# A change to a kernel

A Trainium2 kernel in raw Bass. Each change is traced through the code before it is run; then its result is given, and at the end why.

## The inputs

From the reference program:

~~~python
D_MODEL = 1024
BATCH = 1
SEQ = 2048
DEPTH = 2
DEC_BATCH = 1
DEC_SEQ = 64
PAST_LEN = 2048
CHUNK = 64
HEAD_DIM = 64
QBLK = 128
BRANCH_W = D_MODEL // 2
H_A = BRANCH_W // HEAD_DIM
A_BACK_CHUNKS = 8
A_WINDOW = A_BACK_CHUNKS * CHUNK
A_REL_CLIP = 128
H_B = BRANCH_W // HEAD_DIM
FORGET_BIAS_INIT = 4.0
H_C = BRANCH_W // HEAD_DIM
KV_C = max(1, H_C // 4)
C_WINDOW = 128
C_BACK_CHUNKS = C_WINDOW // CHUNK
H_D = BRANCH_W // HEAD_DIM
H_IDX = 4
D_IDX = 64
TOPK_MAX = 256
NUM_BUCKETS = 32
T5_MAX_DISTANCE = 128
NORM_EPS = 1e-6
NEG_INF = -1e30
N_AB = DEPTH - DEPTH // 2
N_CD = DEPTH // 2
D_A = H_A * HEAD_DIM
D_B = H_B * HEAD_DIM
D_C = H_C * HEAD_DIM
D_D = H_D * HEAD_DIM
D_MIX = D_A + D_B
AB_SIZES = (D_A, D_A, D_A, D_A, D_B, D_B, D_B, D_B, H_B)
CD_SIZES = (D_C, KV_C * HEAD_DIM, KV_C * HEAD_DIM, D_C, D_D, HEAD_DIM, HEAD_DIM, H_IDX * D_IDX, D_IDX, H_IDX, D_D)
P_AB = sum(AB_SIZES)
P_CD = sum(CD_SIZES)
kernel_name = 'hybrid_chunk_stream_encoder_step'
~~~

The reference program's inputs, by name, type and shape:

~~~text
x_prompt: float32 [1, 2048, 1024]
x_sample: float32 [1, 64, 1024]
cache_a_k: float32 [1, 1, 512, 8, 64]
cache_a_v: float32 [1, 1, 512, 8, 64]
cache_b_k: float32 [1, 1, 2048, 8, 64]
cache_b_v: float32 [1, 1, 2048, 8, 64]
cache_b_logf: float32 [1, 1, 2048, 8]
cache_c_k: float32 [1, 1, 128, 2, 64]
cache_c_v: float32 [1, 1, 128, 2, 64]
cache_d_k: float32 [1, 1, 2048, 64]
cache_d_v: float32 [1, 1, 2048, 64]
cache_d_idx: float32 [1, 1, 2048, 64]
norm_g: float32 [2, 1024]
w_in_ab: float32 [1, 1024, 4104]
b_forget: float32 [1, 8]
a_rel_table: float32 [1, 257, 8]
w_out_ab: float32 [1, 1024, 1024]
w_in_cd: float32 [1, 1024, 2756]
sinks_c: float32 [1, 8]
w_out_cd: float32 [1, 1024, 1024]
t5_table: float32 [32, 16]
final_g: float32 [1024]
~~~

## The kernel

This version passes the check below. Parts that the changes do not touch are left out, as marked.

~~~python
import numpy as np
import concourse.bass as bass
from concourse import mybir
from contextlib import ExitStack
F32 = mybir.dt.float32
BF16 = mybir.dt.bfloat16
F32R = mybir.dt.float32r
I32 = mybir.dt.int32
ALU = mybir.AluOpType
ACT = mybir.ActivationFunctionType
AX = mybir.AxisListType
P = 128
# ... lines 13 to 17 left out
ROWS = NB * P
HD = 64
# ... lines 20 to 61 left out
    def sem(name):
        sems.append(nc.alloc_semaphore(f"{prefix}_{name}"))
        return sems[-1]
    return sb, ps, sem
class BiasTiles:
# ... lines 67 to 130 left out
    def keep(self, dve, n):
# ... lines 132 to 137 left out
        elif k == 1:
# ... lines 139 to 142 left out
def first_norm(nc, d, h_hi, h_lo):
    with ExitStack() as st:
        sb, ps, sem = allocate(nc, st, "norm1")
# ... lines 146 to 155 left out
        ident = sb("ident", [P, P])
        pT = [ps(f"pT{k}") for k in range(4)]
        consts, squared, varied, rooted, scaled, fixed, turned, kept, rounded, split = (sem(n) for n in (
            "consts", "squared", "varied", "rooted", "scaled", "fixed", "turned", "kept", "rounded", "split"))
# ... lines 160 to 165 left out
        with nc.Block() as block:
            @block.sync
            def _(sp):
                tiles.load(sp)
                sp.dma_start(g[:], d.g1).then_inc(consts, 16)
                sp.dma_start(ident[:], d.ident).then_inc(consts, 16)
# ... lines 172 to 195 left out
            def _(pool):
                nc.gpsimd.memset(expo[:], -0.5).then_inc(fixed, 1)
                pool.wait_ge(fixed, 1)
                for b in range(NB):
# ... lines 200 to 202 left out
                    nc.gpsimd.tensor_tensor(x[b % NX][:], x[b % NX][:], rstd[:, b:b + 1].broadcast_to([P, D]), ALU.mult
                                            ).then_inc(scaled, 1)
            @block.tensor
            def _(pe):
                pe.wait_ge(consts, 32)
                for b in range(NB):
                    pe.wait_ge(scaled, b + 1)
                    for q in range(G):
# ... lines 211 to 213 left out
                        for k in range(CHUNK_TILES):
                            f = (q * CHUNK_TILES + k) * P
                            last = nc.tensor.transpose(pT[u % 4][:, k * P:(k + 1) * P], x[b % NX][:, f:f + P], ident[:])
# ... lines 217 to 220 left out
            def _(dve):
                def variance(b):
                    dve.wait_ge(squared, b + 1)
                    nc.vector.tensor_scalar(var[:, b:b + 1], ss[:, b:b + 1], 1.0 / D, EPS, ALU.mult, ALU.add
# ... lines 225 to 233 left out
                for b in range(NB):
# ... lines 235 to 238 left out
                    for q in range(G):
# ... lines 240 to 242 left out
                        nc.vector.tensor_tensor(h[b % 2][:, ks, :],
                                                pT[u % 4][:].rearrange("p (k n) -> p k n", k=CHUNK_TILES),
                                                g[:, ks].unsqueeze(2).broadcast_to([P, CHUNK_TILES, P]),
                                                ALU.mult).then_inc(kept, 1)
# ... lines 247 to 313 left out
def project_semaphores(sem, banks=2):
# ... lines 315 to 317 left out
def project_ab(nc, d, h_hi, h_lo):
    GW = BANK // 2
    PASSES, GROUPS = 2, 4 * HALF // GW
    with ExitStack() as st:
        sb, ps, sem = allocate(nc, st, "ab")
# ... lines 323 to 399 left out
        with nc.Block() as block:
# ... lines 401 to 479 left out
            def _(dve):
# ... lines 481 to 489 left out
                nc.vector.scalar_tensor_tensor(az[:], z[:], -1.0, z[:], ALU.mult, ALU.max).then_inc(chain, 1)
# ... lines 491 to 500 left out
HEADS = 8
# ... lines 502 to 504 left out
class KeyPlan:
    def __init__(self, caches):
# ... lines 507 to 511 left out
        for h, (kind, n_cache) in enumerate(zip(self.kinds, self.n_cache)):
            for first in range(0, NB, GROUP):
# ... lines 514 to 527 left out
                elif kind == "B":
                    pieces = [(t, max(0, t - first), GROUP - max(0, t - first)) for t in range(first + GROUP)]
                elif first == 0:
# ... lines 531 to 592 left out
def attention_by_keys(nc, d, caches, q_src, k_src, v_src, ck_src, cv_src, out_dst):
    plan = KeyPlan(caches)
    NH, kinds, n_cache, WIDEST = 2 * HEADS, plan.kinds, plan.n_cache, max(caches.values())
# ... lines 596 to 598 left out
    AUX = HD + 4
    VW = HD + 1
    with ExitStack() as st:
        sb, ps, sem = allocate(nc, st, "attAB")
        pair = range(2)
        ident = sb("ident", [P, P])
# ... lines 605 to 612 left out
        q_b = [sb(f"q_b{j}", [AUX, ROWS], F32R) for j in pair]
        k_a = [sb(f"k_a{j}", [P, ROWS], F32R) for j in pair]
        k_b = [sb(f"k_b{j}", [AUX, ROWS], F32R) for j in pair]
        c_a = [sb(f"c_a{j}", [P, WIDEST * P], F32R) for j in pair]
        c_b = [sb(f"c_b{j}", [AUX, WIDEST * P], F32R) for j in pair]
        v = [sb(f"v{j}", [P, NB, VW]) for j in pair]
        v_c = [sb(f"v_c{j}", [P, WIDEST, VW]) for j in pair]
        only_q = sb("only_q", [AUX, 1])
        shown = sb("shown", [AUX, 1])
        ident_r = sb("ident_r", [P, P], F32R)
        NPT = 4
        pt = [sb(f"pt{k}", [P, BANK]) for k in range(NPT)]
        mx = [sb(f"mx{k}", [P, GROUP, 8]) for k in pair]
        nm = [sb(f"nm{k}", [P, GROUP, 1]) for k in pair]
        shift = [sb(f"shift{k}", [P, GROUP, FORGET], F32R) for k in pair]
        o_t = [sb(f"o_t{k}", [VW, BANK]) for k in pair]
        rs = [sb(f"rs{k}", [P, GROUP, 1]) for k in pair]
        o = [sb(f"o{k}", [P, NB, PAIR]) for k in pair]
        p_s = [ps(f"p_s{k}") for k in pair]
        p_t = [ps(f"p_t{k}") for k in range(3)]
        p_o = [ps(f"p_o{k}") for k in pair]
        p_x = ps("p_x")
        raw_in = [sem(f"raw_in{k}") for k in pair]
        forget_in = [sem(f"forget_in{k}") for k in pair]
        v_in = [sem(f"v_in{k}") for k in pair]
        (consts, fixed, ident_kept, rounded, copied, q_split, k_split, scored, s_free, negated, shifted, t_done, exped, valued, o_kept,
         turned, inverted, o_out, o_stored) = (sem(n) for n in (
            "consts", "fixed", "ident_kept", "rounded", "q_copied", "q_split", "k_split", "scored", "s_free", "negated", "shifted", "t_done",
            "exped", "valued", "o_kept", "turned", "inverted", "o_out", "o_stored"))
# ... lines 642 to 650 stand in the diff
            m = ITEMS * h + n
            if n == 2:
                sp.wait_ge(k_split, 2 * h + 1)
            elif n == 1 and h:
                sp.wait_ge(k_split, 2 * h)
            elif h:
                sp.wait_ge(q_split, h)
            src = (k_src, q_src, ck_src)[n](h)
            for half in (slice(0, HD), slice(HD, P)):
                if n == 2:
                    dst = raw[m % 2][half, 0:n_cache[h] * P]
                else:
                    dst = raw[m % 2][half, :].rearrange("p (r c) -> p r c", c=BANK)
                sp.dma_start(dst, src).then_inc(raw_in[m % 2], 16)
        def forget_loads(sp, h):
            j = h % 2
            sp.wait_ge(valued, plan.last_of_head[h - 2] + 1)
            g = h - HEADS
            for dst, src in ((k_b[j][FORGET:AUX, 0:SEQ], d.nf[0, :, g, 0:SEQ]),
                             (k_b[j][FORGET:AUX, SEQ:ROWS], d.nf[1, :, g, SEQ:ROWS]),
                             (c_b[j][FORGET:AUX, :], d.nf[1, :, g, 0:SEQ])):
# ... lines 672 to 675 left out
                sp.wait_ge(s_free, plan.max_of[plan.units_of[h - 2][-1]][-1] + 1)
                sp.wait_ge(bias_turned, 2 * (h - 1))
            sp.dma_start(bias[j][:], d.bias_a[h]).then_inc(bias_in[j], 16)
        def value_loads(pool, h):
            j = h % 2
            if h >= 2:
                pool.wait_ge(valued, plan.last_of_head[h - 2] + 1)
            prompt, own = v_src(h)
            pool.dma_start(v[j][:, 0:LAST, 0:HD], prompt).then_inc(v_in[j], 16)
            pool.dma_start(v[j][:, LAST, 0:HD], own).then_inc(v_in[j], 16)
            pool.dma_start(v_c[j][:, 0:n_cache[h], 0:HD], cv_src(h)).then_inc(v_in[j], 16)
        def store(sp, p):
            sp.wait_ge(o_out, (2 * p + 2) * (NU // NH))
            sp.dma_start(out_dst(p), o[p % 2][:]).then_inc(o_stored, 16)
        def round_item(act, h, n):
            j, m = h % 2, ITEMS * h + n
            act.wait_ge(raw_in[m % 2], 32 * (m // 2 + 1))
            if h >= 2:
                act.wait_ge(valued, plan.last_of_head[h - 2] + 1)
            hi, w, scale = ((k_a, ROWS, 1.0), (q_a, ROWS, HD ** -0.5), (c_a, n_cache[h] * P, 1.0))[n]
# ... lines 696 to 701 stand in the diff
            dve.wait_ge(copied, h + 1)
            nc.vector.scalar_tensor_tensor(q_a[j][HD:P, :], raw[m % 2][HD:P, 0:ROWS], HD ** -0.5,
                                           q_a[j][HD:P, :].bitcast(F32), ALU.mult, ALU.subtract).then_inc(q_split, 1)
        def split_keys(pool, h, n):
            j, m = h % 2, ITEMS * h + n
            pool.wait_ge(rounded, m + 1)
            hi, lo, w = ((k_a, k_b, ROWS), None, (c_a, c_b, n_cache[h] * P))[n]
            nc.gpsimd.tensor_tensor(lo[j][0:HD, 0:w], raw[m % 2][0:HD, 0:w], hi[j][0:HD, 0:w].bitcast(F32), ALU.subtract
                                    ).then_inc(k_split, 1)
        def kind_of(c):
            return kinds[plan.units[plan.chunks[c][0]][0]]
        def bank_free(pe, g):
            if g >= 2:
                last = plan.order[g - 2]
                if isinstance(last, int):
                    pe.wait_ge(s_free, last + 1)
                elif last[0] == "row":
                    pe.wait_ge(row_kept, last[1] + 1)
                else:
                    pe.wait_ge(bias_kept, 2 * last[1] + last[2] + 1)
        with nc.Block() as block:
# ... lines 723 to 733 stand in the diff
                        if n == 1 and kinds[h] == "B":
                            forget_loads(sp, h)
                    if h % 2 == 1 and h >= 3:
                        store(sp, h // 2 - 1)
                store(sp, NH // 2 - 1)
                sp.wait_ge(o_stored, 16 * (NH // 2))
            @block.gpsimd
            def _(pool):
                for h in range(NH):
                    value_loads(pool, h)
                    split_keys(pool, h, 0)
                    split_keys(pool, h, 2)
                    if kinds[h] == "A":
                        j = h % 2
                        pool.wait_ge(bias_kept, 2 * h + 2)
                        at = BAND + 1
                        while at < len(BIAS_ORDER):
                            n = 1
                            while at + n < len(BIAS_ORDER) and BIAS_ORDER[at + n] == BIAS_ORDER[at] + n:
                                n += 1
                            first = BIAS_ORDER[at]
                            done = nc.gpsimd.tensor_copy(bias_t[j][:, at * P:(at + n) * P], bias_t[j][:, first * P:(first + n) * P])
                            at += n
                        done.then_inc(bias_laid, 1)
            @block.tensor
            def _(pe):
                def operands(h, b, t):
                    j = h % 2
                    if b < LAST or t == n_cache[h]:
                        k0 = t if b < LAST else LAST
                        return k_a[j], k_b[j], slice(k0 * P, (k0 + 1) * P)
                    return c_a[j], c_b[j], slice(t * P, (t + 1) * P)
                def maximum(m):
                    u, i, _, a, n = plan.maxima[m]
                    h, blocks = plan.units[u]
                    j, b, g = h % 2, blocks[i], plan.use[m]
# ... lines 770 to 775 stand in the diff
                            pe.wait_ge(forget_in[j], 16 * 3 * ((h - HEADS) // 2 + 1))
                    if b == LAST and a == 0:
                        pe.wait_ge(k_split, 2 * h + 2)
                    bank_free(pe, g)
                    tiles = b + 1 if b < LAST else n_cache[h] + 1
                    rows = slice(b * P, (b + 1) * P)
                    if b < LAST:
                        parts = [(0, k_a[j], k_b[j], a, n)]
                    else:
                        old = min(n, n_cache[h] - a)
                        parts = [(0, c_a[j], c_b[j], a, old)] if old > 0 else []
                        if a + n > n_cache[h]:
                            parts.append((n - 1, k_a[j], k_b[j], LAST, 1))
                    diagonal = kinds[h] == "B" and a + n == tiles
                    for x, (at, hi, lo, k0, w) in enumerate(parts):
                        out, ks = p_s[g % 2][:, at * P:(at + w) * P], slice(k0 * P, (k0 + w) * P)
                        nc.tensor.matmul(out, q_a[j][:, rows], hi[:, ks], start=(x == 0), stop=False)
                        done = nc.tensor.matmul(out, q_b[j][:, rows], lo[:, ks], start=False,
                                                stop=(x + 1 == len(parts) and not diagonal))
                    if diagonal:
                        done = nc.tensor.matmul(p_s[g % 2][:, (n - 1) * P:n * P], identb[:], tri[:], start=False, stop=True)
                    done.then_inc(scored, 1)
                def shift_row(u):
# ... lines 799 to 801 left out
                    for i in range(len(blocks)):
                        done = nc.tensor.matmul(p_s[g % 2][0:FORGET, i * P:(i + 1) * P], shift[u % 2][:, i, :], ident_r[:],
                                                start=(i == 0), stop=(i + 1 == len(blocks)))
                    done.then_inc(row_turned, 1)
                def turn_bias(h):
                    j = h % 2
                    pe.wait_ge(bias_in[j], 16 * (h // 2 + 1))
                    for x, offsets in enumerate((range(0, 4), range(4, 5))):
                        g = plan.use["bias", h, x]
                        bank_free(pe, g)
                        for n, o in enumerate(offsets):
                            done = nc.tensor.transpose(p_s[g % 2][:, n * P:(n + 1) * P],
                                                       bias[j][:, (BAND - o) * P:(BAND - o + 1) * P], ident[:])
                        done.then_inc(bias_turned, 1)
                def scores(c):
# ... lines 817 to 823 left out
                    for x, (t, i0, n, at) in enumerate(pieces):
# ... lines 825 to 829 left out
                        done = nc.tensor.matmul(out, lo[:, ks], q_b[j][:, cols], start=False,
# ... lines 831 to 835 left out
                def values(c):
                    u, pieces = plan.chunks[c]
                    h, blocks = plan.units[u]
                    j = h % 2
                    if c == plan.chunks_of[u][0] and u >= 2:
                        pe.wait_ge(o_kept, u - 1)
                    if c == plan.first_of_head[h]:
                        pe.wait_ge(v_in[j], 16 * 3 * (h // 2 + 1))
                    pe.wait_ge(exped, c + 1)
                    for x, (t, i0, n, at) in enumerate(pieces):
                        if blocks[0] < LAST:
                            left = v[j][:, t, :]
                        else:
                            left = v_c[j][:, t, :] if t < n_cache[h] else v[j][:, LAST, :]
                        end = c == plan.chunks_of[u][-1] and x + 1 == len(pieces)
                        done = nc.tensor.matmul(p_o[u % 2][0:VW, i0 * P:(i0 + n) * P], left, pt[c % NPT][:, at * P:(at + n) * P],
                                                start=(c == plan.chunks_of[u][0] and x == 0), stop=end)
                    done.then_inc(valued, 1)
                def turn(u):
                    pe.wait_ge(o_kept, u + 1)
                    if u >= 1:
                        pe.wait_ge(o_out, u)
                    for i in range(len(plan.units[u][1])):
# ... lines 859 to 867 stand in the diff
                    if n:
                        shift_row(u - 1)
                shift_row(plan.early[-1])
                scores(0)
                scores(1)
                for c in range(NT):
                    if c + 2 < NT:
                        scores(c + 2)
                    for m in plan.max_at[c]:
                        maximum(m)
                    for u in plan.rows_at[c]:
                        shift_row(u)
                    for h in plan.bias_at[c]:
                        turn_bias(h)
                    values(c)
                    for u in plan.turn_at[c]:
                        turn(u)
                for u in plan.turn_at[NT] + plan.turn_at[NT + 1]:
                    turn(u)
            @block.scalar
            def _(act):
                def exponent(c):
                    w = plan.width[c]
                    act.wait_ge(t_done if kind_of(c) == "B" else t_biased, c + 1)
                    if c >= NPT:
                        act.wait_ge(valued, c - NPT + 1)
                    src = p_t[c % 3] if kind_of(c) == "B" else s_t[c % NST]
                    nc.scalar.activation(pt[c % NPT][:, 0:w], src[:, 0:w], ACT.Exp).then_inc(exped, 1)
                def keep_row(u):
                    h, blocks = plan.units[u]
                    g = plan.use["row", u]
                    w = len(blocks) * P
                    act.wait_ge(row_turned, u + 1)
                    nc.scalar.activation(q_b[h % 2][SHIFT:FORGET, blocks[0] * P:blocks[0] * P + w],
                                         p_s[g % 2][SHIFT:FORGET, 0:w], ACT.Copy).then_inc(row_kept, 1)
                def keep(u):
                    w = len(plan.units[u][1]) * P
                    act.wait_ge(valued, plan.chunks_of[u][-1] + 1)
# ... lines 906 to 911 stand in the diff
                    keep_row(u)
                for c in range(NT):
                    exponent(c)
                    for u in plan.rows_at[c]:
                        keep_row(u)
                    if c >= 1 and plan.chunks[c - 1][0] != plan.chunks[c][0]:
                        keep(plan.chunks[c - 1][0])
                    if c in places:
                        round_item(act, *places[c])
                keep(NU - 1)
            @block.vector
            def _(dve):
                def reduce(m):
                    u, i, nth, a, n = plan.maxima[m]
                    g = plan.use[m]
                    dve.wait_ge(scored, m + 1)
                    out, src = mx[u % 2][:, i, nth:nth + 1], p_s[g % 2][:, 0:n * P]
                    h, blocks = plan.units[u]
                    if kinds[h] == "B":
                        nc.vector.tensor_reduce(out, src, AX.X, ALU.max).then_inc(s_free, 1)
                    else:
                        b = blocks[i]
                        col = (a - b + BAND if b < LAST else a) * P
                        if m >= 2:
                            dve.wait_ge(s_free, m - 1)
                        if m == plan.max_of[plan.units_of[h][0]][0]:
                            dve.wait_ge(bias_in[h % 2], 16 * (h // 2 + 1))
                        nc.vector.tensor_tensor_reduce(
                            out=junk[m % 2][:, 0:n * P], in0=src, in1=bias[h % 2][:, col:col + n * P], scale=1.0, scalar=LOWEST,
                            op0=ALU.add, op1=ALU.max, accum_out=out).then_inc(s_free, 1)
                def negate(u):
                    n = len(plan.units[u][1])
                    nths = plan.maxima[plan.max_of[u][-1]][2] + 1
                    hi, lo = (shift[u % 2][:, 0:n, SHIFT + x:SHIFT + x + 1] for x in range(2))
                    dve.wait_ge(s_free, plan.max_of[u][-1] + 1)
                    nc.vector.tensor_reduce(nm[u % 2][:, 0:n, :], mx[u % 2][:, 0:n, 0:nths], AX.X, ALU.max, negate=True
                                            ).then_inc(negated, 1)
                    dve.wait_ge(negated, 2 * u + 1)
                    if u >= 2:
                        dve.wait_ge(row_turned, u - 1)
# ... lines 952 to 957 stand in the diff
                        g = plan.use["bias", h, x]
                        if h >= 2:
                            dve.wait_ge(bias_laid, h - 1)
                        dve.wait_ge(bias_turned, 2 * h + x + 1)
                        nc.vector.tensor_copy(bias_t[j][:, x * BANK:x * BANK + w], p_s[g % 2][:, 0:w]).then_inc(bias_kept, 1)
                def add_bias(c):
                    h = plan.units[plan.chunks[c][0]][0]
                    if c == plan.first_of_head[h]:
                        dve.wait_ge(bias_laid, h + 1)
                    if c >= NST:
                        dve.wait_ge(exped, c - NST + 1)
                    dve.wait_ge(t_done, c + 1)
                    for at, n, x in plan.bias_runs(c):
                        done = nc.vector.tensor_tensor(s_t[c % NST][:, at * P:(at + n) * P], p_t[c % 3][:, at * P:(at + n) * P],
                                                       bias_t[h % 2][:, x * P:(x + n) * P], ALU.add)
                    done.then_inc(t_biased, 1)
                def output(u):
                    h, blocks = plan.units[u]
                    n, p = len(blocks), h // 2
                    view = p_x[:].rearrange("p (i c) -> p i c", c=P)
                    dve.wait_ge(turned, u + 1)
                    nc.vector.reciprocal(rs[u % 2][:, 0:n, :], view[:, 0:n, HD:VW]).then_inc(inverted, 1)
                    dve.wait_ge(inverted, u + 1)
                    if u % (2 * NU // NH) == 0 and p >= 2:
                        dve.wait_ge(o_stored, 16 * (p - 1))
# ... lines 983 to 1008 stand in the diff
                    for m in plan.max_of[u]:
                        reduce(m)
                    negate(u)
                add_bias(0)
                add_bias(1)
# ... lines 1014 to 1019 stand in the diff
                            negate(plan.maxima[m][0])
                    for h in plan.bias_at[c]:
                        keep_bias(h)
                    for u in plan.turn_at[c]:
                        output(u)
                    if c in places and places[c][1] == 1:
                        split_queries(dve, places[c][0])
                for u in plan.turn_at[NT] + plan.turn_at[NT + 1]:
                    output(u)
BLOCK_ORDER = list(range(NB))
NQ, MOST = 3, 2
class BlockPlan:
    def __init__(self, kind, n_cache):
        self.n_cache = n_cache
        self.block = BLOCK_ORDER if kind == "D" else list(range(NB))
        self.units = [(p, x) for p in range(NB) for x in range(2)]
        self.parts, self.parts_of = [], []
        self.fills, self.fills_of = [], []
        self.chunks, self.chunks_of = [], []
# ... lines 1039 to 1118 left out
def attention_by_blocks(nc, d, kind, q_first, key_srcs, out_dst):
# ... lines 1120 to 1122 left out
    NK = {"C": 2, "D": 1}[kind]
    SHIFT = HD
    AUX = HD + 2
    VW = HD + 1
    NRAW, NPT, NST, NMASK, NES = 4, 4, 3, 3, 8
    with ExitStack() as st:
        sb, ps, sem = allocate(nc, st, "att" + kind)
        pair, kvs = range(2), range(NK)
        ident = sb("ident", [P, P])
        ident_r = sb("ident_r", [P, P], F32R)
        raw = [sb(f"raw{k}", [P, RC * BANK]) for k in pair]
        k_a = [sb(f"k_a{g}", [P, ROWS], F32R) for g in kvs]
        k_b = [sb(f"k_b{g}", [AUX, ROWS], F32R) for g in kvs]
        c_a = [sb(f"c_a{g}", [P, n_cache * P], F32R) for g in kvs]
        c_b = [sb(f"c_b{g}", [AUX, n_cache * P], F32R) for g in kvs]
        v = [sb(f"v{g}", [P, NB, VW]) for g in kvs]
        v_c = [sb(f"v_c{g}", [P, n_cache, VW]) for g in kvs]
        q_raw = [sb(f"q_raw{k}", [P, HEADS, P]) for k in range(NRAW)]
        q_a = [sb(f"q_a{k}", [P, HEADS, P], F32R) for k in range(NQ)]
        q_b = [sb(f"q_b{k}", [AUX, HEADS, P], F32R) for k in range(NQ)]
        only_q = sb("only_q", [AUX, 1])
# ... lines 1144 to 1150 left out
        shift = [sb(f"shift{k}", [P, GROUP, AUX], F32R) for k in pair]
        o_t = [sb(f"o_t{k}", [VW, BANK]) for k in pair]
# ... lines 1153 to 1169 left out
        (consts, fixed, ident_kept, bias_turned, bias_kept, key_rounded, key_split, v_in, q_rounded, q_copied, q_split,
         mask_turned, mask_kept, near_q, near_k, scored, part_done, negated, shifted, row_turned, row_kept, t_done, t_biased,
         exped, valued, o_kept, turned, inverted, o_out, sink_less, sink_out, sinks_set) = (sem(n) for n in (
            "consts", "fixed", "ident_kept", "bias_turned", "bias_kept", "key_rounded", "key_split", "v_in", "q_rounded",
# ... lines 1174 to 1181 left out
        FIXED = 4 * NK + 2 + 2
# ... lines 1183 to 1186 left out
        def key_loads(sp, m):
            g, n = items[m]
            if m >= 2:
                sp.wait_ge(key_split, m - 1)
            own, cached = key_srcs(g)[0:2]
            for half in (slice(0, HD), slice(HD, P)):
                if n == 1:
                    sp.dma_start(raw[m % 2][half, 0:n_cache * P], cached).then_inc(raw_in[m % 2], 16)
                else:
                    sp.dma_start(raw[m % 2][half, :].rearrange("p (r c) -> p r c", c=BANK), own).then_inc(raw_in[m % 2], 16)
        def query_loads(sp, b):
            c = plan.block[b]
            if b >= NRAW:
                sp.wait_ge(q_split, b - NRAW + 1)
            for half in (slice(0, HD), slice(HD, P)):
                for odd in range(2):
                    src = d.qg2[q_first:q_first + TUNITS].rearrange("(c r) p n -> r p c n", r=RC)[
                        c // CHUNK_TILES, odd * HD:(odd + 1) * HD, :, c % CHUNK_TILES * P:(c % CHUNK_TILES + 1) * P]
                    dst = q_raw[b % NRAW][half].rearrange("p (c o) n -> p c o n", o=2)[:, :, odd, :]
                    sp.dma_start(dst, src).then_inc(q_in[b % NRAW], 16)
# ... lines 1207 to 1213 left out
            src = d.adm2[:, (1 - c) * P:2 * P] if c < FIRST_SEL else d.select[c, :, 0:w]
            sp.dma_start(msk[b % NMASK][:, 0:w], src).then_inc(mask_in[b % NMASK], 16)
        def store(sp, b):
            sp.wait_ge(o_out, 2 * b + 2)
            sp.dma_start(out_dst(plan.block[b]), o[b % 2][:]).then_inc(o_stored[b % 2], 16)
        def value_loads(pool, g):
            prompt, own, cached = key_srcs(g)[2:]
            pool.dma_start(v[g][:, 0:LAST, 0:HD], prompt).then_inc(v_in, 16)
            pool.dma_start(v[g][:, LAST, 0:HD], own).then_inc(v_in, 16)
            pool.dma_start(v_c[g][:, :, 0:HD], cached).then_inc(v_in, 16)
        def bank_free(pe, g):
            if g >= 3:
                last = plan.order[g - 3]
                if last[0] == "fill":
                    pe.wait_ge(part_done, plan.last_part[last[1]] + 1)
                elif last[0] == "row":
                    pe.wait_ge(row_kept, last[1] + 1)
                else:
                    pe.wait_ge(mask_kept, plan.masks_before[last[1]] + last[2] + 1)
        with nc.Block() as block:
# ... lines 1234 to 1250 stand in the diff
                    query_loads(sp, b)
                for b in range(2, NB):
                    if b + NRAW - 3 < NB:
                        query_loads(sp, b + NRAW - 3)
                    if kind == "D" and b + 1 < NB:
                        mask_loads(sp, b + 1)
                    if b >= 3:
                        store(sp, b - 3)
                for b in range(NB - 3, NB):
                    store(sp, b)
                sp.wait_ge(o_stored[0], 16 * (LAST // 2 + 1))
                sp.wait_ge(o_stored[1], 16 * (LAST // 2))
            @block.gpsimd
            def _(pool):
                def prepare(b):
                    s = b % NQ
                    pool.wait_ge(q_rounded, b + 1)
                    nc.gpsimd.tensor_scalar(q_b[s][:], q_a[s][0:AUX].bitcast(F32), only_q[:, 0:1], None, ALU.mult
                                            ).then_inc(q_copied, 1)
                    if kind == "D":
# ... lines 1271 to 1288 left out
                pool.wait_ge(fixed, FIXED)
# ... lines 1290 to 1318 left out
            def _(pe):
                def operands(x, p, t):
                    g, b = group(x), plan.block[p]
                    if b < LAST or t == n_cache:
                        k0 = t if b < LAST else LAST
                        return k_a[g], k_b[g], k0
                    return c_a[g], c_b[g], t
                def turn_bias():
                    for n in range(4):
                        bank = (p_t + p_o)[n]
                        for y in range(4):
                            h = n % 2 * 4 + y
                            col = (1 - n // 2) * P
                            done = nc.tensor.transpose(bank[:, y * P:(y + 1) * P], bias[:, h, col:col + P], ident[:])
                        done.then_inc(bias_turned, 1)
# ... lines 1334 to 1343 left out
                def fill(f):
# ... lines 1345 to 1361 left out
                    for y, (i, a, n, at) in enumerate(runs):
# ... lines 1363 to 1366 left out
                        done = nc.tensor.matmul(out, q_b[s][:, h, :], lo[:, ks], start=False, stop=(y + 1 == len(runs)))
                    done.then_inc(scored, 1)
                def shift_row(u):
# ... lines 1370 to 1372 left out
                    for i in range(GROUP):
                        done = nc.tensor.matmul(p_s[g % 3][0:AUX, i * P:(i + 1) * P], shift[u % 2][:, i, :], ident_r[:],
                                                start=(i == 0), stop=(i + 1 == GROUP))
                    done.then_inc(row_turned, 1)
                def scores(c):
# ... lines 1378 to 1384 left out
                    elif c >= 2:
# ... lines 1386 to 1390 left out
                    done = nc.tensor.matmul(out, lo[:, ks], q_b[s][:, hs, :], start=False, stop=plan.by_dve[c])
# ... lines 1392 to 1396 left out
                def values(c):
# ... lines 1398 to 1408 left out
                    else:
                        left = v_c[g][:, t, :] if t < n_cache else v[g][:, LAST, :]
                    nc.tensor.matmul(p_o[u % 2][0:VW, :], left, pt[c % NPT][:], start=(c == first), stop=(c == last)
                                     ).then_inc(valued, 1)
                def turn(u):
# ... lines 1414 to 1416 left out
                    for i in range(GROUP):
                        done = nc.tensor.transpose(p_x[:, i * P:i * P + VW], o_t[u % 2][:, i * P:(i + 1) * P], ident[0:VW, 0:VW])
                    done.then_inc(turned, 1)
                pe.wait_ge(consts, N_CONST)
                pe.wait_ge(fixed, FIXED)
                pe.wait_ge(ident_kept, 1)
                turn_bias()
# ... lines 1424 to 1450 left out
            def _(act):
# ... lines 1452 to 1469 left out
                def keep_row(u):
                    b, x = plan.units[u]
                    g = plan.use["row", u]
                    act.wait_ge(row_turned, u + 1)
                    nc.scalar.activation(q_b[b % NQ][SHIFT:AUX, x * GROUP:(x + 1) * GROUP, :],
                                         p_s[g % 3][SHIFT:AUX, :].rearrange("p (h n) -> p h n", n=P), ACT.Copy).then_inc(row_kept, 1)
                def exp_sinks(u):
                    act.wait_ge(sink_less, u + 1)
                    if u >= NES:
                        act.wait_ge(o_out, u - NES + 1)
                    nc.scalar.activation(e_sink[u % NES][:], sunk[u % 2][:], ACT.Exp).then_inc(sink_out, 1)
                def exponent(c):
                    if plan.by_dve[c]:
                        act.wait_ge(t_biased, plan.biased[c])
                    else:
                        act.wait_ge(t_done, c + 1)
                    if c >= NPT:
                        act.wait_ge(valued, c - NPT + 1)
                    src = s_t[plan.biased[c] % NST] if plan.by_dve[c] else p_t[c % 2]
                    nc.scalar.activation(pt[c % NPT][:], src[:], ACT.Exp).then_inc(exped, 1)
                def keep(u):
                    act.wait_ge(valued, plan.chunks_of[u][-1] + 1)
# ... lines 1492 to 1497 stand in the diff
                    round_queries(b)
                for m in range(1, len(items)):
                    round_keys(m)
                for b in plan.early_blocks:
                    for k in range(plan.masks_before[b + 1] - plan.masks_before[b]):
                        keep_mask(b, k)
                for u in plan.early:
                    keep_row(u)
                    if kind == "C":
                        exp_sinks(u)
                for c in range(NT):
                    exponent(c)
                    for u in plan.rows_at[c]:
                        keep_row(u)
                        if kind == "C":
                            exp_sinks(u)
                    for b in plan.blocks_at[c]:
                        round_queries(b)
                    for b, k in plan.masks_at[c]:
                        keep_mask(b, k)
# ... lines 1518 to 1521 left out
            def _(dve):
                def split_keys(m):
                    g, n = items[m]
                    hi, lo, w = ((k_a, k_b, ROWS), (c_a, c_b, n_cache * P))[n]
# ... lines 1526 to 1528 left out
                def split_queries(b):
                    s = b % NQ
                    dve.wait_ge(q_copied, b + 1)
                    nc.vector.scalar_tensor_tensor(q_a[s][HD:P], q_raw[b % NRAW][HD:P], HD ** -0.5, q_a[s][HD:P].bitcast(F32),
                                                   ALU.mult, ALU.subtract).then_inc(q_split, 1)
# ... lines 1534 to 1539 left out
                def reduce(f):
# ... lines 1541 to 1544 left out
                    for m in parts:
# ... lines 1546 to 1551 left out
                        elif is_near:
# ... lines 1553 to 1576 left out
                def add_bias(c):
# ... lines 1578 to 1586 left out
                    elif n < 2:
# ... lines 1588 to 1594 left out
                def output(u):
# ... lines 1596 to 1598 left out
                    sums = view[:, :, HD:VW]
# ... lines 1600 to 1608 left out
                    nc.vector.tensor_tensor(o[b % 2][:, x * GROUP * HD:(x + 1) * GROUP * HD].rearrange("p (h c) -> p h c", c=HD),
                                            view[:, :, 0:HD], rs[u % 2][:].broadcast_to([P, GROUP, HD]), ALU.mult).then_inc(o_out, 1)
                for g in kvs:
                    for tile, first in ((k_b, HD), (c_b, HD)):
                        nc.vector.memset(tile[g][first:AUX, :].bitcast(F32), 1.0).then_inc(fixed, 1)
                    nc.vector.memset(v[g][:, :, HD:VW], 1.0).then_inc(fixed, 1)
                    nc.vector.memset(v_c[g][:, :, HD:VW], 1.0).then_inc(fixed, 1)
# ... lines 1616 to 1618 left out
                nc.vector.memset(only_q[HD:AUX, :], 0.0).then_inc(fixed, 1)
                dve.wait_ge(fixed, FIXED)
                dve.wait_ge(consts, N_CONST)
                nc.vector.tensor_copy(ident_r[:], ident[:]).then_inc(ident_kept, 1)
# ... lines 1623 to 1653 left out
def mix_out(nc, d, tag, o_dram, gate_of, w_dram, x_dram, g_dram, hT, rows_dram):
    final = hT is None
    with ExitStack() as st:
        sb, ps, sem = allocate(nc, st, tag)
        W_hi, W_lo = sb("W_hi", [P, KT, D], F32R), sb("W_lo", [P, KT, D], F32R)
        ident = sb("ident", [P, P])
        g = sb("g", [P, D] if final else [P, KT])
        expo = sb("expo", [P, 1])
        pair = range(2)
# ... lines 1663 to 1679 left out
        consts, fixed, passed_sp = sem("consts"), sem("fixed"), sem("passed_sp")
# ... lines 1681 to 1711 left out
        with nc.Block() as block:
            @block.sync
            def _(sp):
                sp.dma_start(ident[:], d.ident).then_inc(consts, 16)
# ... lines 1716 to 1776 left out
            def _(pool):
                nc.gpsimd.memset(expo[:], -0.5).then_inc(fixed, 1)
                pool.wait_ge(fixed, 1)
                def gate(n, s):
                    pool.wait_ge(sig[s], n + 1)
                    pool.wait_ge(rows_in[s], n * 48 + 48)
                    nc.gpsimd.tensor_tensor(gt[s][:], gt[s][:], sg[s][:], ALU.mult).then_inc(gated[s], 1)
                    pool.wait_ge(gated[s], n + 1)
                    nc.gpsimd.tensor_tensor(o[s][:], o[s][:], gt[s][:], ALU.mult).then_inc(mixed[s], 1)
# ... lines 1786 to 1796 left out
            def _(pe):
                pe.wait_ge(consts, 32)
                def lead(n, s):
# ... lines 1800 to 1802 left out
                    for q in range(G):
                        for k in range(CHUNK_TILES):
                            f = (q * CHUNK_TILES + k) * P
                            last = nc.tensor.transpose(pM[q][:, k * P:(k + 1) * P], o[s][:, f:f + P], ident[:])
# ... lines 1807 to 1819 left out
                def turn_normed(n, s):
# ... lines 1821 to 1823 left out
                    for q in range(G):
                        for k in range(CHUNK_TILES):
                            f = (q * CHUNK_TILES + k) * P
                            last = nc.tensor.transpose(pH[q][:, k * P:(k + 1) * P], xn[s][:, f:f + P], ident[:])
# ... lines 1828 to 1836 left out
            def _(dve):
# ... lines 1838 to 1848 left out
                def keep_normed(n, s):
                    for q in range(G):
                        dve.wait_ge(h_turned[s], n * G + q + 1)
                        ks = slice(q * CHUNK_TILES, (q + 1) * CHUNK_TILES)
                        nc.vector.tensor_tensor(hT[:, ks, bass.ds((n * 2 + s) * P, P)],
                                                pH[q][:].rearrange("p (k n) -> p k n", k=CHUNK_TILES),
                                                g[:, ks].unsqueeze(2).broadcast_to([P, CHUNK_TILES, P]),
                                                ALU.mult).then_inc(h_kept[s], 1)
                def trail(n, s):
# ... lines 1858 to 1864 left out
                    nc.vector.tensor_scalar(var[s][:], ss[s][:], 1.0 / D, EPS, ALU.mult, ALU.add).then_inc(varied[s], 1)
                    if final:
                        dve.wait_ge(normed[s], n + 1)
                        nc.vector.tensor_tensor(xn[s][:], xn[s][:], g[:], ALU.mult).then_inc(h_kept[s], 1)
                    elif not is_first(n, s):
# ... lines 1870 to 1875 left out
        sb, ps, sem = allocate(nc, st, "ix")
# ... lines 1877 to 1893 left out
def index_scores(nc, d, sc):
    with ExitStack() as st:
        sb, ps, sem = allocate(nc, st, "is")
# ... lines 1897 to 1922 left out
        with nc.Block() as block:
# ... lines 1924 to 1991 left out
            def _(dve):
# ... lines 1993 to 2007 left out
                for u, (n, h, a, w, end) in enumerate(units):
# ... lines 2009 to 2017 left out
                    if h == 0:
                        nc.vector.tensor_scalar(dst, rl[u % 3][:, 0:w * P], weight, None, ALU.mult).then_inc(summed, 1)
                    else:
                        dve.wait_ge(summed, place[(n, h - 1, a)] + 1)
                        nc.vector.scalar_tensor_tensor(dst, rl[u % 3][:, 0:w * P], weight, dst, ALU.mult, ALU.add
# ... lines 2023 to 2027 left out
def top_k(nc, d, sc, sem, sb):
# ... lines 2029 to 2046 left out
    fixed, equal, ranked, roomed, gated, greater, chosen, outed, sent = (sem(n) for n in (
        "fixed", "equal", "ranked", "roomed", "gated", "greater", "chosen", "outed", "sent"))
# ... lines 2049 to 2106 left out
    def masks(dve):
# ... lines 2108 to 2120 left out
        for k in range(N_SIGN):
# ... lines 2122 to 2124 left out
            nc.vector.tensor_scalar(junk[0][:, 0:w], sc[n][:], T[:, n:n + 1], -LOWEST, ALU.is_le, ALU.mult
# ... lines 2126 to 2141 left out
        nc.vector.tensor_scalar(left[:], kept[:], -1.0, TOPK + 0.5, ALU.mult, ALU.add).then_inc(fixed, 1)
# ... lines 2143 to 2149 left out
        for n, w in enumerate(widths):
# ... lines 2151 to 2163 left out
            nc.vector.tensor_tensor(gate[:, 0:w], junk[n % 2][:, 0:w], gate[:, 0:w], ALU.mult).then_inc(chosen, 1)
# ... lines 2165 to 2184 left out
        sb, ps, sem = allocate(nc, st, "cd")
# ... lines 2186 to 2316 left out
def kernel(**inputs):
# ... lines 2318 to 2365 left out
    give("ident", _np.eye(P, dtype=_np.float32))
# ... lines 2367 to 2419 left out
~~~

## The check

Each version is built for the chip and then run in the instruction-level simulator with its race detector on. The run must end, and the outputs must be finite and agree with the reference within bounds. A version can fail by a data race, a semaphore race, a deadlock, NaN or inf, wrong values, a read of memory that it has not written, or a refusal by the build. The simulator fills memory that was never written with NaN and refuses most reads of bytes that still belong to an earlier tile. The race detector takes semaphore waits and drains, with what follows from them, as order. Queue order serves between TensorE's matmuls and transposes, except in the row-tile case below; on another engine it does not order a compute instruction's write after an earlier compute instruction's read, whatever the distance. It also counts as data races, when nothing orders them, two engines on one PSUM bank and 32-partition quadrant, reads included; two matmuls from different row tiles of one tiling mode into one bank and quadrant; and two Pool instructions in which different Q7 cores both read or both write the same 16 partitions, the cores being counted from each operand's start partition. A wait on an engine's compute instruction covers its earlier compute instructions. Most reads of SBUF or PSUM bytes last written under another tensor's name are refused, padding included.

## Change 1, to the kernel above

~~~diff
--- before.py
+++ after.py
@@ -642,9 +642,10 @@
         row_turned, row_kept, bias_turned, bias_kept, bias_laid, t_biased = (sem(n) for n in (
             "row_turned", "row_kept", "bias_turned", "bias_kept", "bias_laid", "t_biased"))
         bias_in = [sem(f"bias_in{k}") for k in pair]
-        ident_in = sem("ident_in")
+        ident_in, second_fixed = sem("ident_in"), sem("second_fixed")
         ITEMS = 3
-        FIXED = 2 * 5 + 2 + 2 + 4
+        FIXED = 5 + 2 + 2 + 2
+        SECOND = 5 + 2
         span = lambda h: plan.last_of_head[h] + 1 - plan.first_of_head[h]
         places = {plan.first_of_head[h] + span(h) * (1 + 2 * n) // 9: (h + 1, n) for h in range(NH - 1) for n in range(ITEMS)}
         def item_loads(sp, h, n):
@@ -696,6 +697,10 @@
             nc.scalar.activation(hi[j][:, 0:w], raw[m % 2][:, 0:w], ACT.Copy, scale=scale).then_inc(rounded, 1)
         def split_queries(dve, h):
             j, m = h % 2, ITEMS * h + 1
+            if h == 0:
+                dve.wait_ge(fixed, FIXED)
+            if h == 1:
+                dve.wait_ge(second_fixed, SECOND)
             dve.wait_ge(rounded, m + 1)
             nc.vector.tensor_scalar(q_b[j][0:FORGET, :], q_a[j][0:FORGET, :].bitcast(F32), only_q[0:FORGET, 0:1], None,
                                     ALU.mult).then_inc(copied, 1)
@@ -723,11 +728,13 @@
             @block.sync
             def _(sp):
                 sp.dma_start(ident[:], d.ident).then_inc(ident_in, 16)
+                item_loads(sp, 0, 0)
                 for h in range(NH):
                     if kinds[h] == "A":
                         bias_loads(sp, h)
                     for n in range(ITEMS):
-                        item_loads(sp, h, n)
+                        if h or n == 2:
+                            item_loads(sp, h, n)
                         if h == 0 and n == 1:
                             for dst, src in ((identb, d.identb), (tri, d.tri), (tri_t, d.tri_t)):
                                 sp.dma_start(dst[:], src).then_inc(consts, 16)
@@ -770,6 +777,8 @@
                     if m == 0 or plan.units[plan.maxima[m - 1][0]][0] != h:
                         pe.wait_ge(k_split, 2 * h + 1)
                         pe.wait_ge(q_split, h + 1)
+                        if h == 1:
+                            pe.wait_ge(second_fixed, SECOND)
                         if h == HEADS:
                             pe.wait_ge(consts, 48)
                         if kinds[h] == "B":
@@ -859,9 +868,9 @@
                         done = nc.tensor.transpose(p_x[:, i * P:i * P + VW], o_t[u % 2][:, i * P:(i + 1) * P], ident[0:VW, 0:VW])
                     done.then_inc(turned, 1)
                 pe.wait_ge(ident_in, 16)
+                turn_bias(0)
                 pe.wait_ge(fixed, FIXED)
                 pe.wait_ge(ident_kept, 2)
-                turn_bias(0)
                 for n, u in enumerate(plan.early):
                     for m in plan.max_of[u]:
                         maximum(m)
@@ -906,6 +915,7 @@
                     if u >= 2:
                         act.wait_ge(turned, u - 1)
                     nc.scalar.activation(o_t[u % 2][:, 0:w], p_o[u % 2][0:VW, 0:w], ACT.Copy).then_inc(o_kept, 1)
+                item_loads(act, 0, 1)
                 for n in range(ITEMS):
                     round_item(act, 0, n)
                 for u in plan.early:
@@ -952,6 +962,17 @@
                     nc.vector.tensor_copy(hi, nm[u % 2][:, 0:n, :]).then_inc(negated, 1)
                     dve.wait_ge(negated, 2 * u + 2)
                     nc.vector.tensor_tensor(lo, nm[u % 2][:, 0:n, :], hi.bitcast(F32), ALU.subtract).then_inc(shifted, 1)
+                def fix_second(x):
+                    if x < 3:
+                        nc.vector.memset((k_b, c_b, q_b)[x][1][HD:AUX, :].bitcast(F32), 1.0).then_inc(second_fixed, 1)
+                    elif x == 3:
+                        nc.vector.memset(v[1][:, :, HD:VW], 1.0).then_inc(second_fixed, 1)
+                        nc.vector.memset(v_c[1][:, :, HD:VW], 1.0).then_inc(second_fixed, 1)
+                    else:
+                        tile = (k_b, c_b)[x - 4]
+                        dve.wait_ge(second_fixed, x - 3)
+                        nc.vector.tensor_scalar(tile[1][HD:AUX, :], tile[1][HD:AUX, :].bitcast(F32), shown[HD:AUX, 0:1], None,
+                                                ALU.mult).then_inc(second_fixed, 1)
                 def keep_bias(h):
                     j = h % 2
                     for x, w in enumerate((BANK, P)):
@@ -983,26 +1004,23 @@
                     nc.vector.tensor_tensor(o[p % 2][:, blocks[0]:blocks[0] + n, h % 2 * HD:(h % 2 + 1) * HD],
                                             view[:, 0:n, 0:HD], rs[u % 2][:, 0:n, :].broadcast_to([P, n, HD]), ALU.mult
                                             ).then_inc(o_out, 1)
-                for j in pair:
-                    nc.vector.memset(k_b[j][HD:AUX, :].bitcast(F32), 1.0).then_inc(fixed, 1)
-                    nc.vector.memset(c_b[j][HD:AUX, :].bitcast(F32), 1.0).then_inc(fixed, 1)
-                    nc.vector.memset(q_b[j][HD:AUX, :].bitcast(F32), 1.0).then_inc(fixed, 1)
-                    nc.vector.memset(v[j][:, :, HD:VW], 1.0).then_inc(fixed, 1)
-                    nc.vector.memset(v_c[j][:, :, HD:VW], 1.0).then_inc(fixed, 1)
+                nc.vector.memset(k_b[0][HD:AUX, :].bitcast(F32), 1.0).then_inc(fixed, 1)
+                nc.vector.memset(q_b[0][HD:AUX, :].bitcast(F32), 1.0).then_inc(fixed, 1)
                 for k in pair:
                     nc.vector.memset(shift[k][:].bitcast(F32), 0.0).then_inc(fixed, 1)
                 nc.vector.memset(only_q[0:HD, :], 1.0).then_inc(fixed, 1)
                 nc.vector.memset(only_q[HD:AUX, :], 0.0).then_inc(fixed, 1)
                 dve.wait_ge(ident_in, 16)
+                nc.vector.tensor_copy(ident_r[:], ident[:]).then_inc(ident_kept, 1)
                 nc.vector.tensor_reduce(shown[HD:AUX, :], ident[HD:AUX, HD:FORGET], AX.X, ALU.max).then_inc(ident_kept, 1)
-                dve.wait_ge(ident_kept, 1)
-                dve.wait_ge(fixed, FIXED - 4)
-                for tile, w in ((k_b, ROWS), (c_b, WIDEST * P)):
-                    for j in pair:
-                        nc.vector.tensor_scalar(tile[j][HD:AUX, :], tile[j][HD:AUX, :].bitcast(F32), shown[HD:AUX, 0:1], None,
-                                                ALU.mult).then_inc(fixed, 1)
-                dve.wait_ge(fixed, FIXED)
-                nc.vector.tensor_copy(ident_r[:], ident[:]).then_inc(ident_kept, 1)
+                nc.vector.memset(c_b[0][HD:AUX, :].bitcast(F32), 1.0).then_inc(fixed, 1)
+                nc.vector.memset(v[0][:, :, HD:VW], 1.0).then_inc(fixed, 1)
+                nc.vector.memset(v_c[0][:, :, HD:VW], 1.0).then_inc(fixed, 1)
+                dve.wait_ge(ident_kept, 2)
+                dve.wait_ge(fixed, FIXED - 2)
+                for tile in (k_b, c_b):
+                    nc.vector.tensor_scalar(tile[0][HD:AUX, :], tile[0][HD:AUX, :].bitcast(F32), shown[HD:AUX, 0:1], None,
+                                            ALU.mult).then_inc(fixed, 1)
                 keep_bias(0)
                 split_queries(dve, 0)
                 for u in plan.early:
@@ -1014,6 +1032,8 @@
                 for c in range(NT):
                     if c + 2 < NT and kind_of(c + 2) == "A":
                         add_bias(c + 2)
+                    if c % 2 == 0 and c // 2 < 6:
+                        fix_second(c // 2)
                     for m in plan.max_at[c]:
                         reduce(m)
                         if m == plan.max_of[plan.maxima[m][0]][-1]:
@@ -1234,17 +1254,15 @@
             @block.sync
             def _(sp):
                 sp.dma_start(ident[:], d.ident).then_inc(consts, 16)
+                key_loads(sp, 0)
                 sp.dma_start(bias[:], (d.bias_c if kind == "C" else d.bias_d).rearrange("h p n -> p h n")).then_inc(consts, 16)
                 if kind == "C":
                     sp.dma_start(sink[:], d.sinks.broadcast_to([P, HEADS])).then_inc(consts, 16)
                 else:
                     sp.dma_start(identb[:], d.identb).then_inc(consts, 16)
-                key_loads(sp, 0)
-                query_loads(sp, 0)
                 if kind == "D":
                     for b in range(NMASK):
                         mask_loads(sp, b)
-                query_loads(sp, 1)
                 for m in range(1, len(items)):
                     key_loads(sp, m)
                 for b in range(2, NRAW - 1):
@@ -1492,6 +1510,8 @@
                     if u >= 2:
                         act.wait_ge(turned, u - 1)
                     nc.scalar.activation(o_t[u % 2][:], p_o[u % 2][0:VW, :], ACT.Copy).then_inc(o_kept, 1)
+                query_loads(act, 0)
+                query_loads(act, 1)
                 act.wait_ge(fixed, FIXED)
                 round_keys(0)
                 for b in plan.early_blocks:
~~~

### Trace

1. The diff, hunk by hunk.
 - Semaphores: `second_fixed` is new, `FIXED = 5 + 2 + 2 + 2` (11), `SECOND = 5 + 2` (7).
 - `split_queries`: DVE waits on `fixed` for h = 0 and on `second_fixed` for h = 1.
 - SP: `item_loads(sp, 0, 0)` comes first, and item (0,1) leaves SP.
 - `maximum`: PE waits `second_fixed` for head 1.
 - PE: `turn_bias(0)` moves before the `fixed` and `ident_kept` waits.
 - ACT: `item_loads(act, 0, 1)` is added at its start.
 - DVE: `fix_second(x)` is new. It touches slot 1 of k_b, c_b, q_b, v and v_c.
 - DVE prologue: only slot 0 is initialised, and `ident_r` is copied earlier.
 - DVE main loop: `if c % 2 == 0 and c // 2 < 6: fix_second(c // 2)`.
 - C/D attention: `key_loads(sp, 0)` moves earlier, and query loads 0 and 1 move from SP to ACT.

2. Count of `fixed`. Memsets of k_b[0] and q_b[0] give 2, the two shift tiles give 4, and the two only_q memsets give 6. Memsets of c_b[0], v[0] and v_c[0] give 9, and the two `tensor_scalar` on k_b[0] and c_b[0] give 11. `dve.wait_ge(fixed, FIXED - 2)` asks for 9, all of which are issued before it. FIXED = 11 matches.

3. `ident_kept`. The ident_r copy gives 1 and the `shown` reduce gives 2. DVE waits for 2 before reading `shown`, and PE waits for 2 before `shift_row` reads ident_r. Both follow `dve.wait_ge(ident_in, 16)`, so ident is landed. Nothing is lost here.

4. Count of `second_fixed`. x = 0, 1, 2 give one each (3), x = 3 gives two (5), x = 4 and x = 5 give one each (7). x = 4 scales k_b[1] after waiting for 1, the k_b[1] memset. x = 5 scales c_b[1] after waiting for 2, the c_b[1] memset. `shown` was already waited on by the same queue. The total equals SECOND, and every increment comes from DVE.

5. When do those seven arrive? `fix_second(c // 2)` runs at c = 0, 2, 4, 6, 8, 10. The running totals issued are 1 at c = 0, 2 at c = 2, 3 at c = 4, 5 at c = 6, 6 at c = 8 and 7 at c = 10. Who waits for 7? PE does in `maximum` for head 1. DVE does too, in `split_queries(dve, 1)`: `if h == 1: dve.wait_ge(second_fixed, SECOND)`. The DVE wait sits in the very queue that makes the increments, so its position must come after c = 10.

6. Position of `split_queries(dve, 1)`. DVE calls it at the end of iteration c where `c in places and places[c][1] == 1`. The key for h = 0, n = 1 is `plan.first_of_head[h] + span(h) * (1 + 2 * n) // 9`, that is 0 + span(0)*3//9. For it to reach 10, span(0) must be at least 30 chunks. How long is head 0?

7. Head 0 is of kind "A": `keep_bias(0)` and `turn_bias(0)` serve it, and the forget index is `g = h - HEADS`. The chunk-forming lines are left out, so the size must be derived from printed consumers. `k_b[j][FORGET:AUX, SEQ:ROWS]` together with "SEQ = 2048" and one LAST block indicates 17 blocks of 128. `for first in range(0, NB, GROUP)` steps by units; `p_s` banks hold 512 columns and `shift_row` places one block per 128 columns, consistent with GROUP = 4. That gives units of 4, 4, 4, 4 and 1 blocks.

8. Work per unit. `turn_bias` uses offsets 0 to 4, so a block sees at most 5 key tiles. Unit 0 has 1+2+3+4 = 10 tile pairs. Each of units 1 to 3 has 20, in pieces by key tile of 1, 2, 3, 4, 4, 3, 2, 1 blocks. The last block has its window of 512 cached keys (4 tiles) and its own tile, 5 if `n_cache` is 4. Total: 10 + 60 + 5 = 75.

9. Are pieces packed into a chunk? `for x, (t, i0, n, at) in enumerate(pieces)` in both `scores` and `values` uses several pieces per chunk, with column start `at`. `pt` is one BANK of four tiles wide, and `plan.bias_runs(c)` joins runs. Full packing gives 3 + 5 + 5 + 5 + 2 = 20 chunks. Packing in plain key order, (1+2), 3, 4, 4, 3, (2+1), gives 6 for a full unit and 3 + 18 + 2 = 23 in all. Only one key tile per chunk would give 4 + 24 + 5 = 33, and the multi-piece loops and `at` speak against that.

10. With span 20, places for head 1 are c = 2 (n = 0), c = 6 (n = 1), c = 11 (n = 2). With span 23 the n = 1 place is 69//9 = 7. In both cases DVE has issued `fix_second` for x = 0, 1, 2, 3 only, total 5. At the end of iteration 6 (or 7), DVE meets `wait_ge(second_fixed, 7)`. The missing two increments belong to x = 4 at c = 8 and x = 5 at c = 10, later in the same DVE stream. No other engine increments `second_fixed`. DVE therefore cannot pass that wait. PE then stalls on `q_split`, `s_free` or `exped`, and the others behind it.

11. Remaining places. Item loads: SP brings m = 0 into raw[0], ACT brings m = 1 into raw[1], and SP brings m = 2 into raw[0] after `k_split` 1. `raw_in[0]` sees 32 from m = 0; m = 2 follows `k_split`, itself after `rounded`, hence after the 32 had been waited on. `raw_in[1]` gets both increments of m = 1 from ACT; m = 3 from SP waits for `k_split` 2 on the Pool, whose second split waits `rounded` 3, and ACT rounds item 1 before item 2. No mixed increments meet one wait.

12. `turn_bias(0)` before `fixed`. It reads bias[0] after `bias_in` and ident after `ident_in`, and writes p_s, which nobody has used yet in this block. DVE reads p_s in `keep_bias(0)` after `bias_turned`. SP queues bias 0 with no dependence on DVE. This closes.

13. Slot 1 overlaps. Pool writes k_b[1][0:HD] while DVE writes rows HD:AUX, so the bytes differ. v[1] column HD differs from the DMA's 0:HD. `split_queries(1)` writes q_b[1][0:FORGET], overlapping the memset of HD:AUX; the new wait is there to order that pair, and it is the wait that blocks.

14. C/D loads. `query_loads(act, 0)` and `(act, 1)` have no wait for b < NRAW, each uses its own `q_in` slot, and ACT reaches them before any rounding that needs them. `key_loads(sp, 0)` only moves earlier. HWDGE issue from ACT is allowed by the Trainium skill's DMA page. These close.

15. Weighing. The counts, the slot-0 prologue and the moved loads hold. The first fault met is the self-wait of DVE in `split_queries(dve, 1)`: at chunk 6 or 7 it wants 7 increments of which it has issued 5. It is independent of the schedule, and rests only on head 0 having fewer than 30 chunks, which the packing visible in the printed loops supports. The forecast is a deadlock.

Verdict before the run: it deadlocks (chance of passing: 12 in 100).

### Result

The version deadlocked.

~~~text
DeadlockException: Deadlock detected!
simulate(): machine quiescent with 12 timeline(s) still parked — deadlock:
  Core 0: DVE waits for an instruction of its own.
  The program has branches, so an instruction said to be still to come may never run.
  Core 0: DVE is stuck at I-14708 (EventSemaphore, just before kernel.py:705): attAB_second_fixed (Sem134) is 5 and must be >= 7. DVE I-14732 (TensorScalarPtr, kernel.py:974) would add 1, but comes 17 instructions after this wait, on the same engine; 1 more instruction would add to it.
  Core 0: PE is stuck at I-6343 (EventSemaphore, just before kernel.py:812): attAB_shifted (Sem116) is 3 and must be >= 4. DVE I-14727 (TensorTensor, kernel.py:964) would add 1, but comes 14 instructions after I-14708, where DVE is stuck; 76 more instructions would add to it.
  Core 0: PL is stuck at I-5988 (TensorTens
~~~

## Trying a fix

Step 10 found this fault. `attAB_second_fixed` at 5 is x = 0 to 3 issued; the 7 is `SECOND` in `split_queries(dve, 1)`; I-14732 is x = 4's scaling, and the "1 more instruction" x = 5's. All six calls must precede chunk 6.

~~~diff
--- before.py
+++ after.py
@@ -1033,6 +1033,6 @@
                     if c + 2 < NT and kind_of(c + 2) == "A":
                         add_bias(c + 2)
-                    if c % 2 == 0 and c // 2 < 6:
-                        fix_second(c // 2)
+                    if c < 6:
+                        fix_second(c)
                     for m in plan.max_at[c]:
                         reduce(m)
~~~

A count of 5 at the stop places DVE in chunk 6 or 7. One call per chunk from 0 to 5 issues all seven increments before that, and `SECOND` and both waits stay. The two scalings still wait for their own memsets. PE needs the second `q_split` anyway, so its wait adds no cycle. What remains is a race or a wrong value that the stop hid, perhaps in the C/D loads moved to ACT. Chance of passing: 86 in 100.

The patched version passed the check.

The run confirms that the stop is gone and that nothing hid behind it in the simulator; the patched version was not run on a chip. The patch cures the order, keeps both waits and gives up the spacing over every second chunk. "All six calls must precede chunk 6" is too strict: the wait ends its iteration, so a call at the top of chunk 6 would do. Calls before the loop would also serve.

## Why change 1 failed

The deciding rule is in the code: an engine's stream cannot pass its own unmet wait, so every increment that only this engine makes has to be issued before the wait that counts it. A chip would hang too: the Trainium skill's overview gives each engine one instruction stream with its own program counter, and VectorE's queue is strict FIFO. Before the change the prologue issued the slot 1 memsets and scalings ahead of the loop.

The trace in hindsight. The forecast was right. Step 5 decided it by finding the wait in the queue that makes the increments, and step 10 followed it to the stop. Steps 7 to 9 inferred head 0's 20 to 23 chunks, since the chunk-forming lines are left out; the message settles that the call falls at c = 6, since I-14727 in `negate` comes between the stop and x = 4's scaling at the top of chunk 8 and so lies in chunk 7; it does not settle the exact span.

Step 5 is slightly too strict in asking for a position "after c = 10": the end of iteration 10 would do, as step 6 reckons.

Step 10 is false on where PE stops: it names `q_split`, `s_free` or `exped`, and the message finds PE on `attAB_shifted`.

Step 11 is false in saying that m = 3 waits for `k_split` 2: m = 3 is item n = 0 of h = 1, so `item_loads` takes its `elif h:` branch and SP waits for `q_split` 1. DVE raises that after `rounded` 2, hence after ACT's wait for 32 on `raw_in[1]`, so the step's conclusion holds.

To carry over. When an engine waits for a count that only its own instructions raise, find the increment that completes the count and check that it is issued before the wait. Where the two stand in a loop, as here, compare their iterations and, within one iteration, their places.
